# A change to a kernel

A Trainium2 kernel in Tile. Each change is traced through the code before it is run; then its result is given, and at the end why.

## The inputs

From the reference program:

~~~python
D_MODEL = 1024
BATCH = 1
SEQ = 512
DEPTH = 1
GRID_W = 64
CTX_LEN = 256
N_DA_HEADS = 4
DA_HEAD_DIM = 64
DA_V_DIM = 2 * DA_HEAD_DIM
QK_WIDTH = N_DA_HEADS * 2 * DA_HEAD_DIM
ATTN_WIDTH = N_DA_HEADS * DA_V_DIM
N_FOURIER_GROUPS = 4
FOURIER_GROUP_DIM = 128
FOURIER_WIDTH = N_FOURIER_GROUPS * FOURIER_GROUP_DIM
MIX_WIDTH = ATTN_WIDTH + FOURIER_WIDTH
IN_PROJ_WIDTH = 2 * QK_WIDTH + ATTN_WIDTH + FOURIER_WIDTH
ROPE_THETA = 10000.0
ROPE_AXIS_DIM = DA_HEAD_DIM // 2
Q_BLOCK = 128
N_GROUPS = 4
EXPERTS_PER_GROUP = 8
N_EXPERTS = N_GROUPS * EXPERTS_PER_GROUP
TOP_K = 2
D_EXPERT = 512
MOE_BLOCK = 128
N_MOD = 6
EPS = 1e-6
DEPTH_2 = 2
N_MIXERS = 2
N_A_LAYERS = (DEPTH_2 + 1) // 2
N_B_LAYERS = DEPTH_2 // 2
NORM_EPS = 1e-5
D_FF = 4 * D_MODEL
S5_WIDTH = D_MODEL
S5_GROUP = 16
S5_GROUPS = S5_WIDTH // S5_GROUP
S5_STATE = 64
S5_CHUNK = 128
S5_DT_MIN = 0.001
S5_DT_MAX = 0.1
M2_D_INNER = 2 * D_MODEL
M2_HEADDIM = 64
M2_HEADS = M2_D_INNER // M2_HEADDIM
M2_GROUPS = 4
def setup_inputs(seed=0):
    out = dict(first_inputs(seed))
    for name, value in second_inputs(seed + 1).items():
        if name != "x":
            out[name + "_2"] = value
    return out
def setup_inputs(seed=0):
    import zlib
    import numpy as np
    out = dict(_drawn_inputs(seed))
    spreads = {}
    factors = {'g_mix_norm': 8.0,
     'g_ffn_norm': 4.646,
     'lambda_q1': 8.0,
     'lambda_k1': 8.0,
     'lambda_q2': 2.842,
     'lambda_k2': 48.416,
     'g_subln': 8.0,
     'b_router_group': 8.0,
     'b_router_expert': 8.0,
     'g_final': 2.722,
     'norm_mix_g_2': 8.578,
     's5_lambda_re_2': 64.0,
     's5_lambda_im_2': 49.832,
     's5_log_dt_2': 58.072,
     's5_b_re_2': 64.0,
     's5_b_im_2': 64.0,
     's5_c_re_2': 64.0,
     's5_c_im_2': 64.0,
     's5_b_glu_2': 29.921,
     'm2_conv_b_2': 41.829,
     'm2_d_2': 200.0,
     'm2_norm_g_2': 28.311,
     'norm_mlp_g_2': 4.136}
    for name, (base, spread) in spreads.items():
        noise = np.random.default_rng([zlib.crc32(name.encode()), seed]).standard_normal(out[name].shape)
        drawn = base * np.exp(spread * noise) if base else spread * noise
        out[name] = jnp.asarray(drawn.astype(out[name].dtype))
    for name, factor in factors.items():
        out[name] = (out[name] * factor).astype(out[name].dtype)
    return out
~~~

## The kernel

This version passes the check below. Parts that the changes do not touch are left out, as marked.

~~~python
import math
from contextlib import ExitStack
import numpy as np
import concourse.bass as bass
import concourse.tile as tile
from concourse import mybir
F32 = mybir.dt.float32
F32R = mybir.dt.float32r
BF = mybir.dt.bfloat16
I32 = mybir.dt.int32
AF = mybir.ActivationFunctionType
ALU = mybir.AluOpType
# ... lines 13 to 15 left out
ADD, SUB, MUL, MAX, MIN = ALU.add, ALU.subtract, ALU.mult, ALU.max, ALU.min
EQ, GE, GT, LE, LT = ALU.is_equal, ALU.is_ge, ALU.is_gt, ALU.is_le, ALU.is_lt
D = 1024
# ... lines 19 to 21 left out
def const_tables():
# ... lines 23 to 36 left out
    axis, i, half = d // 32, d % 16, (d % 32) // 16
    ang = (pos[:, axis] * inv[i][None, :]).astype(f).astype(np.float64).T
    t["rope"] = np.stack([np.cos(ang), np.where(half == 0, -1.0, 1.0)[:, None] * np.sin(ang)], 1).astype(f)
# ... lines 40 to 46 left out
INPUTS = [
# ... lines 48 to 53 left out
    "m2_w_out_2", "final_norm_g_2",
# ... lines 55 to 59 left out
        self.t, self.at, self.o = t, {}, 0
    def tile(self, shape, dt, tag=None, name=None):
        n = int(np.prod(shape[1:]))
        if tag not in self.at:
            self.at[tag] = self.o
            self.o += n
            assert self.o <= self.t.shape[1]
        o = self.at[tag]
        v = self.t[0:shape[0], o:o + n]
        if dt != F32:
            v = v.bitcast(dt)
        if len(shape) == 2:
            return v
        nm = "abcd"[:len(shape) - 1]
        return v.rearrange("p (%s) -> p %s" % (" ".join(nm), " ".join(nm)), **dict(zip(nm, shape[1:])))
class Build:
# ... lines 76 to 79 left out
        self.line = self.pinned = None
# ... lines 81 to 91 left out
    def psum_s(self, shape=(128, 512), name="s"):
# ... lines 93 to 95 left out
    def raw(self, src, shape, name="w", q=None):
        w = self.rawp.tile(list(shape), F32, tag="raw", name=name)
# ... lines 98 to 109 left out
    def pin(self, i):
        if self.pinned:
            if self.line is not True:
# ... lines 113 to 122 left out
    def wunits(self, w2d, r0, c0, K=8, nc_=256, wp=None):
        kn = self.ucap // nc_
        for k0 in range(0, K, kn):
            n = min(kn, K - k0)
            r = r0 + k0 * 128
            src = w2d[r:r + n * 128, c0:c0 + nc_].rearrange("(k p) n -> p k n", p=128)
# ... lines 129 to 132 left out
    def gemm_T(self, w2d, r0, c0, rhs, n=512, K=8, nm=2, units=None):
        outs = [[self.psum(name="pt") for _ in range(nm)] for _ in rhs]
        units = units or list(self.wunits(w2d, r0, c0, K, nm * 128))
# ... lines 136 to 143 left out
    def gemm_halves(self, w2d, c0, outs, rhs):
        for k0 in (0, 4):
            units = list(self.wunits(w2d, k0 * 128, c0, 4, 256))
# ... lines 147 to 151 left out
    def gemm_tok(self, w2d, c0, lhs, npair, parts=((0, 8),)):
# ... lines 153 to 155 left out
        for r, K in parts:
            units = [(r // 128 + k, h, l) for k, h, l in self.wunits(w2d, r, c0, K, 256)]
# ... lines 158 to 163 left out
    def rsqrt_small(self, v, shape, pool, name):
        nc = self.nc
        T = lambda dt, n: pool.tile(list(shape), dt, tag=name + n, name=name + n)
# ... lines 167 to 235 left out
    def ada_two(self, w2d, n, pool):
        nc = self.nc
        w = pool.tile([128, 8, 512], F32, tag="w", name="adaw")
        for k0 in (0, 4):
            nc.sync.dma_start(w[:, k0:k0 + 4],
                              w2d[k0 * 128:(k0 + 4) * 128, n * 512:(n + 1) * 512].rearrange("(k p) n -> p k n", p=128))
        return w
    def ada_two_sum(self, w):
        nc = self.nc
        pt = self.psum_z(name="ada")
# ... lines 246 to 249 left out
        sb = self.tp.tile([128, 512], F32, tag="ada", name="adasb")
        nc.scalar.activation(sb, pt, AF.Copy)
        return sb
    def ada_cols(self, w2d, c, n):
        nc = self.nc
        acc = self.adap.tile([128, 512], F32, tag="acc", name="adaacc", bufs=2)
        for k in range(8):
            w = self.adap.tile([128, 512], F32, tag="w", name="adaw", bufs=3)
            nc.sync.dma_start(w, w2d[k * 128:(k + 1) * 128, n * 512:(n + 1) * 512])
            ck = self.sil[:, c * 16 + k:c * 16 + k + 1]
            if k == 0:
                nc.vector.tensor_scalar(acc, w, ck, None, op0=MUL)
            else:
                nc.vector.scalar_tensor_tensor(acc, w, ck, acc, op0=MUL, op1=ADD)
        return self.split(acc, (128, 512), self.adap, name="acc")
    def ada_list(self, items):
        nc = self.nc
        todo = []
        def total(acc, b, pt, dst, bias):
            for j in range(2):
                i = nc.tensor.matmul(pt, self.row1[:, 3 - b:7 - b], acc[j], start=(b == 0 and j == 0), stop=(b == 3 and j == 1),
# ... lines 271 to 280 left out
        for w2d, c, n0, dst, bias in items:
            pt = None
            for b in range(4):
                acc = self.ada_cols(w2d, c, n0 + b)
                if b == 0:
                    pt = self.psum_z((4, 512), name="ada")
                todo.append((acc, b, pt, dst, bias))
                yield
                if len(todo) == 2:
                    total(*todo.pop(0))
        for x in todo:
            total(*x)
    def ada_quads(self, items, tile, total):
        nc = self.nc
        for w2d, c, n0, nb, dst, bias in items:
            pt = self.psum_z(name="ada")
            for b in range(nb):
                for k0 in (0, 4):
                    for hf in range(2):
# ... lines 300 to 302 left out
                        nc.sync.dma_start(w, w2d[k0 * 128:(k0 + 4) * 128, c0:c0 + 256].rearrange("(k p) n -> p k n", p=128))
# ... lines 304 to 309 left out
            acc = total()
            nc.scalar.activation(acc, pt, AF.Copy)
            pc = self.psum_z((128, 4, 4), name="pac")
            for q in range(4):
                nc.tensor.matmul(pc[:, q], acc[:, q * 128:(q + 1) * 128], self.selc, start=True, stop=True,
# ... lines 315 to 321 left out
    def row_bcast(self, dst, col):
        nc = self.nc
        for k4 in range(2):
            pt = self.psum((128, 4, 128), name="prow")
            for k in range(4):
                nc.tensor.transpose(pt[:, k], col[:, 4 * k4 + k:4 * k4 + k + 1].to_broadcast([128, 128]), self.ident)
            nc.scalar.activation(dst[:, k4 * 512:(k4 + 1) * 512], pt.rearrange("p k q -> p (k q)"), AF.Copy)
    def pre(self):
        nc, a, tc = self.nc, self.a, self.tc
        wp = self.wp
# ... lines 332 to 334 left out
        mod = tp.tile([128, 16, 2], F32, tag="mod", name="mod")
# ... lines 336 to 363 left out
        def modulated(hf):
            for n in (hf, 2 + hf):
                sb = self.ada_two_sum(w[n])
                pt = self.pst.tile([128, 4, 2], F32, tag="t", name="pcol")
                for q in range(4):
                    nc.tensor.matmul(pt[:, q], sb[:, q * 128:(q + 1) * 128], self.selc[:, 0:2], start=True, stop=True,
                                     skip_group_check=True)
                nc.vector.tensor_tensor(mod[:, n * 4:n * 4 + 4], pt,
                                        self.col["bada"][:, n * 4:n * 4 + 4, None].to_broadcast([128, 4, 2]), op=ADD)
            f = slice(4 * hf, 4 * hf + 4)
            nc.vector.tensor_copy(sh[:, :, f], mod[:, 4 * hf:4 * hf + 4, :].rearrange("p k j -> p j k"))
            nc.vector.tensor_scalar(sc[:, :, f], mod[:, 8 + 4 * hf:12 + 4 * hf, :].rearrange("p k j -> p j k"), 1.0, None, op0=ADD)
            nc.vector.tensor_tensor(sc[:, :, f], sc[:, :, f], self.col["g_mix"][:, None, f].to_broadcast([128, 2, 4]), op=MUL)
# ... lines 377 to 417 left out
        at = self.pool(cx, "attn", 2, side="right")
# ... lines 419 to 435 left out
        with tc.high_priority(offset=-200):
# ... lines 437 to 470 left out
        for n in range(4):
            cs = slice(n * 256, n * 256 + 256)
            for t2, pt in enumerate(self.gemm_tok(w_out, n * 256, lhs, 2, ((512, 4), (0, 2)))):
                o = tp.tile([128, 2, 256], F32, tag="ada", name="o")
                nc.vector.tensor_tensor(o, pt, g1[:, None, cs].to_broadcast([128, 2, 256]), op=MUL)
# ... lines 476 to 478 left out
        pt = self.psum_z((16, 128), name="psp")
# ... lines 480 to 493 left out
        nc.vector.tensor_tensor(wrs, wr, sc2[:, :, None].to_broadcast([128, 8, 36]), op=MUL)
        pt = self.psum_z((128, 36), name="pct")
        for k in range(8):
            nc.tensor.matmul(pt, sh2[:, k:k + 1].to_broadcast([128, 128]), wr[:, k], start=(k == 0), stop=(k == 7))
        nc.vector.tensor_tensor(br, pt, br, op=ADD)
# ... lines 499 to 501 left out
        for n in range(4):
# ... lines 503 to 508 left out
            for t2 in range(2):
                ts_ = slice(2 * t2, 2 * t2 + 2)
                o = tp.tile([128, 2, 256], F32, tag="ada", name="o")
                nc.vector.tensor_tensor(o, pt[:, ts_], g1[:, None, cs].to_broadcast([128, 2, 256]), op=MUL)
# ... lines 513 to 530 left out
        for nm, c in (("lgg", slice(0, 4)), ("lge", slice(4, 36))):
            w = c.stop - c.start
            l = tp.tile([128, 4, w], F32, tag=nm, name=nm, bufs=1)
            nc.vector.tensor_tensor(l, plg[:, :, c], rs[:, :, None].to_broadcast([128, 4, w]), op=MUL)
            nc.vector.tensor_tensor(l, l, br[:, None, c].to_broadcast([128, 4, w]), op=ADD)
            lg.append(l)
# ... lines 537 to 555 left out
        self.side = self.ada_quads(ada0[1:], lambda: self.rawp.tile([128, 4, 256], F32, tag="raw", name="adaw"),
                                   lambda: self.nrm.tile([128, 512], F32, tag="sq", name="adaacc"))
        return mod0
    def fourier(self, hh, hl, tp):
        nc, a = self.nc, self.a
        tab = []
        for eo in range(2):
            tab.append(self.raw(a["dft_n"][:, eo].rearrange("p b c n -> p (b c) n"), (128, 4, 256), name="dft"))
        small = self.rawp.tile([128, 2, 512], F32, tag="raw", name="fsm")
# ... lines 565 to 615 left out
        self.at = tp
# ... lines 617 to 659 left out
    def attention(self, h, v, mix):
        nc, tp = self.nc, self.at
        q, kk = self.qq[h], self.kk[h]
        T = lambda n, sh: tp.tile(list(sh), F32, tag=n, name=n)
        on = T("on", [128, 4, 128])
# ... lines 665 to 707 left out
        pt = psT((128, 512), "pmix")
# ... lines 709 to 713 left out
    def exp_acc(self, x, shape, pool, name):
        nc = self.nc
        T = lambda n, dt=F32: pool.tile(list(shape), dt, tag=name + n, name=name + n)
# ... lines 717 to 736 left out
    def router(self, lg, tp):
        nc, a, g = self.nc, self.a, self.g
        tt, ts, stt, red = nc.vector.tensor_tensor, nc.vector.tensor_scalar, nc.vector.scalar_tensor_tensor, nc.vector.tensor_reduce
        T = lambda n, sh: tp.tile(list(sh), F32, tag="r_" + n, name="r_" + n)
        gm, gs, t1, io = T("gm", (128, 4, 1)), T("gs", (128, 4, 1)), T("t1", (128, 4, 4)), T("io", (128, 4, 32))
        gl, el = lg
        b4 = lambda x, n: x.to_broadcast([128, 4, n])
        iota32 = self.iota[:, None, 0:32].to_broadcast([128, 4, 32])
        iota4 = self.iota[:, None, 0:4].to_broadcast([128, 4, 4])
# ... lines 746 to 757 left out
        stt(mc[0], oh.rearrange("p t g -> p (t g)")[:, :, None].to_broadcast([128, 16, 8]), -3.0e38, mc[1], op0=MUL, op1=ADD)
# ... lines 759 to 775 left out
        for s in range(3):
            nc.tensor.matmul(pp[:, s + 1:4], self.ones_b, A[:, s:s + 1].to_broadcast([128, 3 - s, 32]), start=False,
# ... lines 778 to 798 left out
    def one_hot(self, oh, places):
        ne = oh.shape[2]
        self.nc.vector.tensor_tensor(oh, self.places[:, None, None, :].to_broadcast([128, 4, ne, 64]),
                                     places[:, :, :, None].to_broadcast([128, 4, ne, 64]), op=EQ)
# ... lines 803 to 816 left out
    def moe(self):
# ... lines 818 to 823 left out
        last = (id(wu), 1, 1)
        ahead = {last: part(wu, 1, 1, nc.gpsimd)}
        ahead.update({(id(w), kh, i): part(w, i, kh) for w in (wg, wu) for kh in range(2) for i in range(2)
                      if (id(w), kh, i) != last})
# ... lines 828 to 830 left out
        def part_d(e, hf, w=None):
            if w is None:
# ... lines 833 to 840 left out
        with ExitStack() as cx:
# ... lines 842 to 859 left out
            nxt = prepare(0)
# ... lines 861 to 867 left out
            for st in range(8):
                e0 = st * 4
                oh2, xg = nxt
                if st < 7:
                    nxt = prepare(st + 1)
                for pr in range(2):
                    eA = e0 + 2 * pr
                    so = pr * 128
                    quarters = [(nxt[1], nxt[0], 256, (k, k + 2)) for k in range(0, 8, 2)] if st < 7 else []
                    quarters = quarters[2 * pr:2 * pr + 2] if st else quarters[:4 * pr]
                    G, U = gu("G"), gu("U")
                    for w, pt in ((wg, G), (wu, U)):
                        for kh in range(2):
                            if eA == 0 and w is wg:
                                self.gather(xg, oh2, 256, (4 * kh, 4 * kh + 4))
                            ws = [part(w, eA + i, kh) if eA else ahead.pop((id(w), kh, i)) for i in range(2)]
# ... lines 884 to 891 left out
                            if (w is wg) and kh == 0:
# ... lines 893 to 910 left out
                    half = len(quarters) // 2
                    for q in quarters[:half]:
# ... lines 913 to 920 left out
                    for q in quarters[half:]:
# ... lines 922 to 928 left out
                    for kh in range(2):
                        ws = [ahead.pop((id(wd), kh, i)) if eA == 0 and (id(wd), kh, i) in ahead else
# ... lines 931 to 960 left out
    def moe_overflow(self, ws):
# ... lines 962 to 964 left out
        with ExitStack() as cx:
            op = self.pool(cx, "over", 1)
            T = lambda n, sh, dt=F32: op.tile(list(sh), dt, tag="o_" + n, name="o_" + n)
            w, on = T("w", (128, 32)), T("on", (128, 32))
            nb, cum, ni = self.plan
            cur, ei = T("cur", (128, 1)), T("ei", (128, 1), I32)
            ec, base = T("ec", (128, 1)), T("base", (128, 1))
            nc.vector.memset(cur, 0.0)
            n = nc.values_load(ni[0:1, 0:1], min_val=0, max_val=16)
            with tc.For_i(0, n, 1):
                ts(w, cum, cur, None, op0=LE)
# ... lines 976 to 981 left out
                tt(base, cur, base, op=SUB)
                ts(base, base, 1.0, 64.0, op0=ADD, op1=MUL)
                ts(base, base, 1.0, None, op0=ADD)
                ts(cur, cur, 1.0, None, op0=ADD)
                sel = T("sel", (128, 4, 32))
                pl, gt = T("pl", (128, 4, 1)), T("gt", (128, 4, 1))
                onb = on[:, None, :].to_broadcast([128, 4, 32])
# ... lines 989 to 994 left out
                tt(oh, self.iota[:, None, :].to_broadcast([128, 4, 64]), pl.to_broadcast([128, 4, 64]), op=EQ)
# ... lines 996 to 1043 left out
    def end_first(self, scale):
# ... lines 1045 to 1078 left out
        return sg, self.token_bcast(r[:, 1], self.psum_s), self.token_bcast(r[:, 0], self.psum_s)
    def mods2_list(self, layer, mod):
        return [(self.a["ada_w_2"][layer], 1, n, mod[:, n * 4:n * 4 + 16],
                 self.col["bada%d" % layer][:, n * 4:n * 4 + 16]) for n in (0, 4, 8)]
    def mods2_scale(self, layer, mod, o, nm):
        self.nc.vector.scalar_tensor_tensor(mod[:, o:o + 8], mod[:, o:o + 8], 1.0, self.col["%s%d" % (nm, layer)], op0=ADD, op1=MUL)
    def rstd(self, n, ts_=range(4)):
        nc, acc, pool = self.nc, self.acc, self.nrm
        ps = self.psum_s((128, len(ts_)), name="pss")
        for i, t in enumerate(ts_):
            nc.tensor.matmul(ps[:, i:i + 1], acc[:, t * 128:(t + 1) * 128], self.ones[:, 0:1], start=True, stop=True,
                             skip_group_check=True)
        v = pool.tile([128, len(ts_)], F32, tag="nv", name="nv")
        nc.vector.tensor_scalar(v, ps, 1.0 / n, 1e-5, op0=MUL, op1=ADD)
        return self.rsqrt_small(v, (128, len(ts_)), pool, "nr")
    def rstd_bcast(self, n, ts_=range(4)):
        return self.token_bcast(self.rstd(n, ts_), self.psum_s)
    def token_bcast(self, r, psum=None):
        bc = (psum or self.psum)(name="bc")
        for t in range(r.shape[1]):
            self.nc.tensor.transpose(bc[:, t * 128:(t + 1) * 128], r[:, t:t + 1].to_broadcast([128, 128]), self.ident)
        return bc
    def sumsq(self, src, k, c=slice(0, 512)):
        nc = self.nc
        if k == 0:
            if c.start == 0:
                self.acc = self.nrm.tile([128, 512], F32, tag="acc", name="acc", bufs=1)
            nc.scalar.activation(self.acc[:, c], src[:, c], AF.Square)
        else:
            sq = self.nrm.tile([128, 512], F32, tag="sq", name="sq")[:, c]
            nc.scalar.activation(sq, src[:, c], AF.Square)
            nc.vector.tensor_tensor(self.acc[:, c], self.acc[:, c], sq, op=ADD)
    def norm_view(self, scale, shift, view, bc):
        nc, x = self.nc, self.x
        hh, hl = self.B(dt=F32R, name="hh"), self.B(dt=F32R, name="hl")
        for k in range(8):
            t = self.nrm.tile([128, 512], F32, tag="sq", name="t")
            nc.vector.scalar_tensor_tensor(t, x[:, k], scale[:, k:k + 1], bc, op0=MUL, op1=MUL)
# ... lines 1117 to 1121 left out
    def norm_half(self, hh, hl, scale, shift, th, bc):
        nc, x = self.nc, self.x
        c = self.half(th)
        for k in range(8):
            t = self.nrm.tile([128, 512], F32, tag="sq", name="t")[:, c]
            nc.vector.scalar_tensor_tensor(t, x[:, k, c], scale[:, k:k + 1], bc, op0=MUL, op1=MUL)
            h, l = hh[:, k, c], hl[:, k, c]
            nc.scalar.activation(h, t, AF.Identity, bias=shift[:, k:k + 1])
            yield nc.vector.scalar_tensor_tensor(l, t, shift[:, k:k + 1], h.bitcast(F32), op0=ADD, op1=SUB)
    def half(self, th):
        return slice(256 * th, 256 * th + 256)
    def halves(self, w2d, r0, c0, rhs, w=128, nm=2, K=8):
        units = list(self.wunits(w2d, r0, c0, K, w * nm, self.bw))
        def f(th, outs, start):
            c = self.half(th)
            for m, o in enumerate(outs):
                ms = slice(w * m, w * m + w)
                for k, h, l in units:
                    i = self.mm3(o, (h[:, ms], l[:, ms]), [v[:, c] for v in rhs[k]], k == 0 and start[m], k == K - 1)
            return i
        return f
    def boundary(self, last, scale, shift, w2d, blocks):
        tc = self.tc
        self.at_k = {1: [3], 4: [0, 1, 3, 6]}
        hh, hl = self.B(dt=F32R, name="hh"), self.B(dt=F32R, name="hl")
        hx = [(hh[:, k], hl[:, k]) for k in range(8)]
        with ExitStack() as cx:
            self.bw = self.pool(cx, "bw", 6, side="right")
            rstd = lambda th: self.rstd_bcast(D, range(2 * th, 2 * th + 2))[:, 0:256]
            products, rest = last()
            for i, f in enumerate(products):
                rest[i](0, f(0))
            bc = rstd(0)
            ps = [f(1) for f in products]
            n = len(ps)
            for k, iv in enumerate(self.norm_half(hh, hl, scale, shift, 0, bc)):
                for i in range(n):
                    if k == (self.at_k[n][i]):
                        with tc.issue_after(iv.ins):
                            rest[i](1, ps[i])
            fs = [self.halves(w2d, 0, c0, hx, w, nm) for c0, w, nm, _ in blocks]
            outs = [[al((w, 512), name="pt") for _ in range(nm)] for _, w, nm, al in blocks]
            for th in range(2):
                for i, (f, os_) in enumerate(zip(fs, outs)):
                    ip = f(th, [o[:, self.half(th)] for o in os_], [th == 0] * len(os_))
                    if th == 0 and i == 0:
                        with tc.issue_after(ip.ins):
                            bc = rstd(1)
                if th == 0:
                    for _ in self.norm_half(hh, hl, scale, shift, 1, bc):
                        pass
        return hx, outs
    def mlp_first(self, layer, mod, last):
        return self.boundary(last, mod[:, 32:40], mod[:, 24:32], self.a["mlp_w1_2"][layer],
                             [(256 * u, 128, 2, self.psum) for u in range(2)])
    def mlp(self, layer, mod, pool, hx, first):
        nc, a, x = self.nc, self.a, self.x
        w1, w2 = a["mlp_w1_2"][layer], a["mlp_w2_2"][layer]
        for gq in range(8):
            ab = self.B((128, 2, 4, 512), F32R, name="ab")
            for u in range(2):
                if gq:
                    next(self.side, None)
                if gq:
                    (pts,) = self.gemm_T(w1, 0, gq * 512 + u * 256, [(hx, 512)])
                else:
                    pts = first[u]
                for m in range(2):
                    q = pool.tile([128, 512], F32, tag="t2", name="q")
                    r = pool.tile([128, 512], F32, tag="t2", name="r")
                    nc.scalar.activation(r, pts[m], AF.Relu)
                    nc.vector.tensor_tensor(q, r, r, op=MUL)
                    i = 2 * u + m
                    nc.scalar.activation(ab[:, 0, i], q, AF.Copy)
                    nc.vector.tensor_tensor(ab[:, 1, i], q, ab[:, 0, i].bitcast(F32), op=SUB)
            ax = [(ab[:, 0, k], ab[:, 1, k]) for k in range(4)]
            if gq == 7:
                return lambda: self.out_halves(w2, gq * 512, ax, mod[:, 40:48])
            for n in range(4):
                if gq:
                    next(self.side, None)
# ... lines 1203 to 1227 stand in the diff
        if last:
            self.sumsq(self.x[:, k], k, c)
    def finish(self, last):
        nc, x = self.nc, self.x
        o = self.B((128, 4, D), name="o")
        dst = self.out[0].rearrange("(t p) d -> p t d", p=128)
        for th in range(2):
            for f, g in zip(*last):
                g(th, f(th))
            c = self.half(th)
            for k in range(8):
                nc.vector.tensor_scalar(x[:, k, c], x[:, k, c], self.col["fin"][:, k:k + 1], None, op0=MUL)
            r = self.rstd(D, range(2 * th, 2 * th + 2))
            for t in range(2 * th, 2 * th + 2):
                for k4 in range(2):
                    pt = self.psum(name="pfin")
                    for k in range(4):
                        nc.tensor.transpose(pt[:, k * 128:(k + 1) * 128], x[:, k4 * 4 + k, t * 128:(t + 1) * 128], self.ident)
                    nc.scalar.activation(o[:, t, k4 * 512:(k4 + 1) * 512], pt, AF.Copy, scale=r[:, t - 2 * th:t - 2 * th + 1])
                nc.sync.dma_start(dst[:, t], o[:, t])
    def s5_tables(self, op, scr):
        nc, a = self.nc, self.a
        tt, ts, stt = nc.vector.tensor_tensor, nc.vector.tensor_scalar, nc.vector.scalar_tensor_tensor
        self.s5k = [self.dr.tile([8, 16, 15, 16], F32, name="s5k%d" % b) for b in range(8)]
        self.s5d = [[self.dr.tile([128, 1024], F32, name="s5d%d_0" % b), self.dr.tile([128, 1024], F32, name="s5d%d_1" % b),
                     self.dr.tile([128, 4, 256], F32, name="s5c%d" % b)] for b in range(8)]
        self.rho = self.g.tile([128, 64], F32, name="rho")
        Pw = [op.tile([128, 64, 8], F32, "s_P%d" % j) for j in range(2)]
        Qw = [op.tile([128, 64, 9], F32, "s_Q%d" % j) for j in range(2)]
        phc = op.tile([128, 6, 2, 32], F32, "s_phc")
        cf = op.tile([128, 2, 64], F32, "s_cf")
        self.s5_params(scr, Pw, Qw, phc, cf)
        z = scr.tile([8, 112], F32, "s_z")
        nc.vector.memset(z, 0.0)
        for b in range(8):
            nc.gpsimd.dma_start(self.s5k[b][:, :, 0:7, :].rearrange("g h q o -> g h (q o)"), z[:, None, :].to_broadcast([8, 16, 112]))
        return Pw, Qw, phc, cf
    def s5_params(self, sp, Pw, Qw, phc, cf):
        nc, a = self.nc, self.a
        tt, ts, stt = nc.vector.tensor_tensor, nc.vector.tensor_scalar, nc.vector.scalar_tensor_tensor
        T = lambda n, sh=(128, 64), dt=F32: sp.tile(list(sh), dt, tag="s_" + n, name="s_" + n)
        rows = T("rows", (64, 2, 2, 64))
        for i, nm in enumerate(("s5_lambda_re_2", "s5_lambda_im_2")):
            for d in range(2):
                nc.sync.dma_start(rows[:, i, d], a[nm][0])
        ldt = T("ldt")
        nc.sync.dma_start(ldt, bcast_rows(a["s5_log_dt_2"][0], 128))
        lr, li = T("lr"), T("li")
        for i, l in enumerate((lr, li)):
            pt = self.psum((128, 64), name="plam")
            nc.tensor.transpose(pt, rows[:, i].rearrange("g d p -> g (d p)"), self.ident[0:64, 0:64])
            nc.scalar.activation(l, pt, AF.Copy)
        dt, _ = self.exp_acc(ldt, (128, 64), sp, "s_e")
        al, th = T("al"), T("th")
        tt(al, lr, dt, op=MUL)
        tt(th, li, dt, op=MUL)
        er, em = self.exp_acc(al, (128, 64), sp, "s_e")
        k, r, r2, s, c = T("k"), T("r"), T("r2"), T("s"), T("c")
        ts(k, th, 1.0 / (2 * math.pi), 12582912.0, op0=MUL, op1=ADD)
        ts(k, k, 12582912.0, None, op0=SUB)
        p1 = 6.28125
        p2 = float(np.float32(2 * math.pi - p1))
        p2 = float(np.frombuffer((np.frombuffer(np.float32(p2).tobytes(), np.uint32) & np.uint32(0xFFFFF000)).tobytes(), np.float32)[0])
        p3 = 2 * math.pi - p1 - p2
        stt(r, k, -p1, th, op0=MUL, op1=ADD)
        stt(r, k, -p2, r, op0=MUL, op1=ADD)
        stt(r, k, -p3, r, op0=MUL, op1=ADD)
        ts(r, r, 0.5, None, op0=MUL)
        tt(r2, r, r, op=MUL)
        def poly(dst, cs):
            ts(dst, r2, cs[0], cs[1], op0=MUL, op1=ADD)
            for q in cs[2:]:
                tt(dst, dst, r2, op=MUL)
                ts(dst, dst, q, None, op0=ADD)
        f = math.factorial
        poly(s, [(-1) ** i / f(2 * i + 1) for i in range(6, 0, -1)])
        tt(s, s, r2, op=MUL)
        stt(s, s, 1.0, r, op0=ADD, op1=MUL)
        poly(c, [(-1) ** i / f(2 * i) for i in range(7, -1, -1)])
        sn, cm, cn = T("sn"), T("cm"), T("cn")
# ... lines 1308 to 1351 left out
        def powers(o, n):
            done = 1
            step = 0
            while done < n:
                cnt = min(done, n - done)
                so, do = slice(0, cnt), slice(done, done + cnt)
                wr, wi = [pw[:, step, j, :, None].to_broadcast([128, 64, cnt]) for j in range(2)]
# ... lines 1359 to 1375 left out
    def s5_blocks(self, sp, Pw, Qw, phc, cf):
# ... lines 1377 to 1380 left out
        for hb in range(16):
# ... lines 1382 to 1403 left out
            br, bi = [cf[:, j, None, gs, None].to_broadcast([128, 2, 4, 16]) for j in range(2)]
# ... lines 1405 to 1410 left out
            for dst, W, src, n in ((pbv, Pw, Bb, 8), (m3, Qw, Cd, 9)):
                w = [W[j][:, gs, :, None].to_broadcast([128, 4, n, 16]) for j in range(2)]
                x = [src[:, j, :, None, :].to_broadcast([128, 4, n, 16]) for j in range(2)]
# ... lines 1414 to 1425 left out
            tt(dd, dd, self.ident[0:16, None, 0:16].to_broadcast([16, 4, 16]), op=MUL)
# ... lines 1427 to 1438 left out
    def s5_phases(self, sp, phc, b2):
# ... lines 1440 to 1446 left out
        for lv in range(6):
            n = 1 << lv
            so, do = slice(0, n), slice(n, 2 * n)
            wr, wi = [phc[:, lv, j, gs, None].to_broadcast([128, 8, n]) for j in range(2)]
# ... lines 1451 to 1463 left out
    def s5(self, mod, pool, scale, bc, bcx):
# ... lines 1465 to 1468 left out
        hh, hl = self.norm_view(scale, mod[:, 0:8], view, bc)
# ... lines 1470 to 1476 left out
        T = lambda n, **k: pool.tile([128, 8, 64], F32, tag=k.pop("tag", n), name=n, **k)
        lo, hi = slice(0, 64), slice(64, 128)
        n1, n0 = slice(1, 64), slice(0, 63)
        def prepare(b):
# ... lines 1481 to 1494 left out
            pt = self.psum_s((128, 4, 128), name="pU")
# ... lines 1496 to 1503 left out
        def scan(b, U, m1, m2, m3, ct, sf):
            G = self.psum_s((128, 8, 64), name="pG")
# ... lines 1506 to 1516 left out
            for i in range(2):
                g0 = 32 * i + 4 * b
                nc.scalar.activation(rho[:, 4 * i:4 * i + 4, 1:64], self.rho[:, g0:g0 + 4, None].to_broadcast([128, 4, 63]), AF.Copy)
# ... lines 1520 to 1530 left out
        def outputs(b, U, sv, m1, m3):
            y = self.psum_s((128, 4, 128), name="pY")
            for i in range(4):
                for w, m in ((U, m1), (sv, m3)):
                    for hf in range(2):
                        g = hf * 4 + i
                        nc.tensor.matmul(y[hf * 64:hf * 64 + 64, i], w[:, g], m[:, g], start=(w is U), stop=(w is sv),
# ... lines 1538 to 1543 left out
        def features(b):
            for c in (b // 2, 4 + b // 2):
                hs = slice(64 * (c // 4), 64 * (c // 4) + 64)
                pt = self.psum_s((128, 8, 64), name="pgT")
# ... lines 1548 to 1571 left out
        w0 = [self.rawp.tile([128, 2, 2, 256], F32, tag="raw", name="w") for _ in range(4)]
# ... lines 1573 to 1599 left out
        def glu(n, c, pv, pg):
            for m in range(2):
                i = 2 * n + m
                sg = self.nrm.tile([128, 512], F32, tag="sq", name="sg")[:, c]
                nc.scalar.activation(sg, pg[m], AF.Sigmoid, bias=bg[:, 8 + i:9 + i])
                nc.vector.scalar_tensor_tensor(sg, pv[m], bg[:, i:i + 1], sg, op0=ADD, op1=MUL)
                self.residual(i, sg, mod[:, 16 + i:17 + i], c=c)
# ... lines 1607 to 1609 left out
        for i, c in enumerate(cols):
            cur, units = units, list(self.wunits(wglu, 0, cols[i + 1])) if i < 3 else None
            ps = (ps if i % 2 else []) + self.gemm_T(wglu, 0, c, [(gx, 512)], units=cur)
# ... lines 1613 to 1618 left out
        self.mods2_scale(0, mod, 32, "nmlp")
        def left():
            fs = [self.halves(wglu, 0, c0 + 768, gx) for c0 in (0, D)]
            def products(th):
                ps = []
                for f in fs:
                    pt = self.psum((128, 2, 256), name="pt")
                    ps.append([pt[:, 0], pt[:, 1]])
                    f(th, ps[-1], [True, False])
                return ps
            return [products], [lambda th, ps: glu(3, self.half(th), *ps)]
        return left
    def ssd_first(self, mod, last):
        return self.boundary(last, mod[:, 8:16], mod[:, 0:8], self.a["m2_w_in_2"][0], [(5120, 32, 1, self.psum_s)] +
                             [(2048 + (16 + 4 * i) * 128, 128, 1, self.psum) for i in range(2)])
    def ssd(self, mod, pool, hx, first):
# ... lines 1635 to 1651 left out
        def decays():
# ... lines 1653 to 1656 left out
            pt = self.psum_s((128, 4, 32), name="pcT")
# ... lines 1658 to 1674 left out
            stt(e, dtT, -1.0, al[:, None, :].to_broadcast([128, 4, 32]), op0=MUL, op1=MUL)
            yield
            pt = self.psum_s((128, 4, 32), name="pcs")
            nc.tensor.matmul(pt, self.le, e, start=True, stop=True)
            nc.vector.tensor_copy(csT, pt)
            pt = self.psum_s((32, 512), name="pcr")
# ... lines 1681 to 1684 left out
            pt = self.psum_s((128, 4, 32), name="pend")
            nc.tensor.matmul(pt, self.ident[:, 127:128].to_broadcast([128, 128]), csT, start=True, stop=True)
# ... lines 1687 to 1690 left out
        def conv(ch, pt, dst):
            acc = pool.tile([128, 512], F32, tag="t2", name="cacc")
            w = [self.col["convw%d" % k][:, ch:ch + 1] for k in range(4)]
            nc.scalar.activation(acc, pt, AF.Copy, scale=w[3])
            for k in range(1, 4):
                stt(acc[:, k:512], pt[:, 0:512 - k], w[3 - k], acc[:, k:512], op0=MUL, op1=ADD)
            nc.scalar.activation(dst, acc, AF.Silu, bias=self.col["convb"][:, ch:ch + 1])
# ... lines 1698 to 1716 left out
        def mix(g, BC, XZ, side):
# ... lines 1718 to 1720 left out
            pt = self.psum_s((128, 4, 128), name="pBk")
# ... lines 1722 to 1725 left out
            pt = self.psum_s((128, 4, 128), name="pcb")
            for c in range(4):
                nc.tensor.matmul(pt[:, c], BC[:, 0, blk(c)], BC[:, 1, blk(c)], start=True, stop=True, skip_group_check=True)
            tt(cb, pt, self.le[:, None, :].to_broadcast([128, 4, 128]), op=MUL)
# ... lines 1730 to 1733 left out
            for m in range(4):
                pt = self.psum_s((128, 4, 128), name="pxd")
                for c in range(4):
                    nc.tensor.transpose(pt[:, c], xs[:, m, blk(c)], self.ident)
                tt(xd[:, :, m * 128:(m + 1) * 128].rearrange("p c (h q) -> p c h q", q=64),
                   pt.rearrange("p c (h q) -> p c h q", q=64),
                   dtT[:, :, 8 * g + 2 * m:8 * g + 2 * m + 2, None].to_broadcast([128, 4, 2, 64]), op=MUL)
                if m % 2 and g < 3:
                    next(side, None)
            prev = pool.tile([128, 3, 512], F32, tag="prev", name="prev", bufs=1)
            for c in range(3):
                xdd = pool.tile([128, 512], F32, tag="t2", name="xdd")
                nc.gpsimd.tensor_tensor(p8(xdd), p8(xd[:, c]), dec[:, c, hs, None].to_broadcast([128, 8, 64]), op=MUL)
                pt = self.psum_s(name="pst")
                nc.tensor.matmul(pt, Bk[:, c], xdd, start=True, stop=True)
                if c == 0:
                    nc.scalar.activation(prev[:, 0], pt, AF.Copy)
                else:
                    tt(p8(prev[:, c]), p8(prev[:, c - 1]), cdec[:, c, hs, None].to_broadcast([128, 8, 64]), op=MUL)
                    tt(prev[:, c], prev[:, c], pt, op=ADD)
            if g == 3:
                yh = self.B((128, 8, 512), F32R, name="yh")
            for m in range(4):
                next(side, None)
                y = self.psum_s(name="py")
                src = csd[8 * g + 2 * m:8 * g + 2 * m + 2]
                bcs = pool.tile([128, 2, 512], F32, tag="bcs", name="bcs", bufs=3)
                nc.sync.dma_start(bcs, bass.AP(tensor=src.tensor, offset=src.offset, ap=[[0, 128], [512, 2], [1, 512]]))
                heads = []
                for j in range(2):
                    h = 8 * g + 2 * m + j
                    b = bcs[:, j]
                    ec = pool.tile([128, 384], F32, tag="ec", name="ec", bufs=3)
                    nc.scalar.activation(ec, b[:, 128:512], AF.Exp)
                    nc.gpsimd.tensor_tensor(ec, ec, BC[:, 1, 128:512], op=MUL)
                    L = b.rearrange("p (c q) -> p c q", c=4)
                    for c in range(4):
                        ts(L[:, c], L[:, c], csT[:, c, h:h + 1], 0.0, op0=SUB, op1=MIN)
                    nc.scalar.activation(L, L, AF.Exp)
                    tt(L, L, cb, op=MUL)
                    heads.append((L, ec, slice((2 * m + j) * 64, (2 * m + j) * 64 + 64)))
                for c in range(4):
                    for j, (L, ec, pc) in enumerate(heads):
                        nc.tensor.matmul(y[64 * j:64 * j + 64, blk(c)], xd[:, c, pc], L[:, c], start=(c == 0), stop=(c == 0),
                                         tile_position=(0, 64 * j), skip_group_check=True)
                    for j, (L, ec, pc) in enumerate(heads):
                        if c:
                            nc.tensor.matmul(y[64 * j:64 * j + 64, blk(c)], prev[:, c - 1, pc], ec[:, blk(c - 1)], start=False,
                                             stop=True, tile_position=(0, 64 * j), skip_group_check=True)
                stt(xs[:, m], xs[:, m], dcol[:, 4 * g + m:4 * g + m + 1], y, op0=MUL, op1=ADD)
                tt(sz[:, m], sz[:, m], xs[:, m], op=MUL)
                if g == 3:
                    gm = self.col["m2g"][:, 12 + m:13 + m]
                    nc.scalar.activation(yh[:, m], sz[:, m], AF.Copy, scale=gm)
                    stt(yh[:, 4 + m], sz[:, m], gm, yh[:, m].bitcast(F32), op0=MUL, op1=SUB)
                self.sumsq(sz[:, m], m)
            if g == 3:
                for _ in side:
                    pass
                return [(yh[:, k], yh[:, 4 + k]) for k in range(4)]
            bc = self.rstd_bcast(512)
            for _ in side:
                pass
            yh = pool.tile([128, 8, 512], F32R, tag="yh", name="yh", bufs=1)
            for m in range(4):
                t = pool.tile([128, 512], F32, tag="t2", name="t")
                stt(t, sz[:, m], self.col["m2g"][:, 4 * g + m:4 * g + m + 1], bc, op0=MUL, op1=MUL)
                nc.scalar.activation(yh[:, m], t, AF.Copy)
                tt(yh[:, 4 + m], t, yh[:, m].bitcast(F32), op=SUB)
            return [(yh[:, k], yh[:, 4 + k]) for k in range(4)]
        def out(g, yx):
            for n in range(4):
                (pts,) = self.gemm_T(a["m2_w_out_2"][0], g * 512, n * 256, [(yx, 512)], K=4)
                for m in range(2):
                    self.residual(2 * n + m, pts[m], mod[:, 16 + 2 * n + m:17 + 2 * n + m], False)
                yield
        def beside(g, XZ, yx, nxt):
            yield from gates(g, XZ)
            if g:
                yield from out(g - 1, yx)
            if nxt:
                yield from project(g + 1, *nxt)
        new = lambda: (pool.tile([128, 2, 512], F32, tag="BC", name="BC"), self.B((128, 8, 512), name="XZ"))
        cur, yx = new(), None
        dec_steps = decays()
        for _ in project(0, *cur):
            next(dec_steps, None)
        for g in range(4):
# ... lines 1822 to 1833 stand in the diff
            self.ucap = 1024
            self.ps = self.pool(c2, "psa", 2, space=PSUM)
            self.pss = self.pool(c2, "pss", 2, space=PSUM)
            self.pst = self.pool(c2, "pst", 1, space=PSUM)
            self.tp = self.pool(c2, "tp", 2)
            self.tp.tile([128, 56], F32, name="shift2", bufs=1)
            self.w_ctx, self.ada_ctx = ExitStack(), ExitStack()
            self.rawp = self.pool(self.w_ctx, "raws", 4)
            self.wp = self.pool(self.w_ctx, "wps", 2)
            self.adap = self.pool(self.ada_ctx, "adap", 2)
            m0 = self.pre()
        with ExitStack() as c2:
            self.ps = self.pool(c2, "psm", 2, space=PSUM)
            self.moe()
        self.ring_ctx.close()
        self.s5_ctx.close()
        self.ps = self.pool(self.ctx, "psa", 4, space=PSUM)
        self.pss = self.pool(self.ctx, "pss", 3, space=PSUM)
        self.ucap = 1024
        self.rawp = self.pool(self.ctx, "ring2", 6, side="right")
        self.wp = self.pool(self.ctx, "wp", 2, side="right")
        self.nrm = self.pool(self.ctx, "nrm", 3)
        with ExitStack() as c2:
            self.tp = self.pool(c2, "tp2", 2)
            sc = self.end_first(m0[:, 8:16])
        with ExitStack() as c2:
            sp = self.pool(c2, "s5", 4)
            self.tabp = self.pool(c2, "s5tab", 2)
            last = self.s5(m0, sp, *sc)
        hx = self.mlp_first(0, m0, last)
        m1 = self.g.tile([128, 48], F32, name="mod1")
        self.side = self.ada_list(self.mods2_list(1, m1))
        with ExitStack() as c2:
            mp = self.pool(c2, "mlp", 2)
            self.adap = self.pool(c2, "adap2", 2)
            last = self.mlp(0, m0, mp, *hx)
            for _ in self.side:
                pass
            self.mods2_scale(1, m1, 8, "nmix")
            self.mods2_scale(1, m1, 32, "nmlp")
        hx = self.ssd_first(m1, last)
        with ExitStack() as c2:
            last = self.ssd(m1, self.pool(c2, "ssd", 2), *hx)
        hx = self.mlp_first(1, m1, last)
        with ExitStack() as c2:
            last = self.mlp(1, m1, self.pool(c2, "mlp1", 2), *hx)
        with ExitStack() as c2:
            self.bw = self.pool(c2, "bw1", 4, side="right")
            self.finish(last())
def kernel(**inputs):
    import concourse.bacc as bacc
    from concourse.bass_utils import run_bass_kernel_spmd
    nc = bacc.Bacc("TRN2", target_bir_lowering=False, num_devices=1)
    arrays, aps = {}, {}
    host = {k: np.ascontiguousarray(inputs[k]) for k in INPUTS}
    host.update(const_tables())
    for name, v in host.items():
        arrays["in_" + name] = v
        aps[name] = nc.dram_tensor("in_" + name, v.shape, mybir.dt.from_np(v.dtype), kind="ExternalInput").ap()
    out = nc.dram_tensor("out_0", (1, S, D), F32, kind="ExternalOutput").ap()
    with tile.TileContext(nc) as tc:
        with ExitStack() as ctx:
            Build(tc, aps, out, ctx).program()
    r = run_bass_kernel_spmd(nc, [arrays], core_ids=[0])
    return r.results[0]["out_0"]
~~~

## The check

Each version is built for the chip and then run in the instruction-level simulator with its race detector on. The run must end, and the outputs must be finite and agree with the reference within bounds. A version can fail by a data race, a semaphore race, a deadlock, NaN or inf, wrong values, a read of memory that it has not written, or a refusal by the build. The simulator fills memory that was never written with NaN and refuses most reads of bytes that still belong to an earlier tile. Tile gives a tile its slot at its first write; tiles of one tag take their slots in the order in which the code first writes them, while other ready work may be reordered; a deadlock over slots is found when the kernel is built. The race detector takes semaphore waits and drains, with what follows from them, as order. Queue order serves between TensorE's matmuls and transposes, except in the row-tile case below; on another engine it does not order a compute instruction's write after an earlier compute instruction's read, whatever the distance. It also counts as data races, when nothing orders them, two engines on one PSUM bank and 32-partition quadrant, reads included; two matmuls from different row tiles of one tiling mode into one bank and quadrant; and two Pool instructions in which different Q7 cores both read or both write the same 16 partitions, the cores being counted from each operand's start partition. A wait on an engine's compute instruction covers its earlier compute instructions. Most reads of SBUF or PSUM bytes last written under another tensor's name are refused, padding included.

## Change 1, to the kernel above

~~~diff
--- before.py
+++ after.py
@@ -1203,25 +1203,38 @@
                 (pts,) = self.gemm_T(w2, gq * 512, n * 256, [(ax, 512)], K=4)
                 for m in range(2):
                     self.residual(2 * n + m, pts[m], mod[:, 40 + 2 * n + m:41 + 2 * n + m], False)
-    def out_halves(self, w2d, r0, yx, gate, factors=None):
+    def out_halves(self, w2d, r0, yx, gate, n_norm=0):
+        r, held = [], []
         fs = [self.halves(w2d, r0, n * 256, yx, K=4) for n in range(4)]
-        by = factors and factors()
-        def products(f):
+        def products(n):
             def g(th):
                 pt = self.psum((128, 2, 256), name="pt")
-                f(th, [pt[:, 0], pt[:, 1]], [True, False])
+                fs[n](th, [pt[:, 0], pt[:, 1]], [True, False])
+                if n_norm and th == 0 and n == 0:
+                    r.append(self.rstd(n_norm))
+                if n_norm and th == 0 and n == 1:
+                    by = self.nrm.tile([128, 512], F32, tag="acc", name="tokby", bufs=1)
+                    self.nc.scalar.activation(by, self.token_bcast(r[0], self.psum_s), AF.Copy)
+                    r.append(by)
                 return pt
             return g
+        def add(n, th, pt):
+            if n_norm:
+                t = self.nrm.tile([128, 512], F32, tag="sq", name="ptn").rearrange("p (m n) -> p m n", m=2)
+                self.nc.vector.tensor_tensor(t, pt, r[1][:, None, self.half(th)].to_broadcast([128, 2, 256]), op=MUL)
+                pt = t
+            for m in range(2):
+                self.residual(2 * n + m, pt[:, m], gate[:, 2 * n + m:2 * n + m + 1], c=self.half(th))
         def rest(n):
             def g(th, pt):
-                if by is not None:
-                    t = self.nrm.tile([128, 2, 256], F32, tag="sq", name="ptn")
-                    self.nc.vector.tensor_tensor(t, pt, by[:, None, self.half(th)].to_broadcast([128, 2, 256]), op=MUL)
-                    pt = t
-                for m in range(2):
-                    self.residual(2 * n + m, pt[:, m], gate[:, 2 * n + m:2 * n + m + 1], c=self.half(th))
+                if n_norm and th == 0 and n == 0:
+                    held.append(pt)
+                    return
+                if held:
+                    add(0, 0, held.pop())
+                add(n, th, pt)
             return g
-        return [products(f) for f in fs], [rest(n) for n in range(4)]
+        return [products(n) for n in range(4)], [rest(n) for n in range(4)]
     def residual(self, k, src, gate, last=True, c=slice(0, 512)):
         xs = self.x[:, k, c]
         self.nc.vector.scalar_tensor_tensor(xs, src, gate, xs, op0=MUL, op1=ADD)
@@ -1822,12 +1835,7 @@
             nxt = new() if g < 3 else None
             yx = mix(g, *cur, beside(g, cur[1], yx, nxt))
             cur = nxt
-        def factors():
-            bc = self.rstd_bcast(512)
-            sb = self.nrm.tile([128, 512], F32, tag="sq", name="bcs")
-            nc.scalar.activation(sb, bc, AF.Copy)
-            return sb
-        return lambda: self.out_halves(a["m2_w_out_2"][0], 3 * 512, yx, mod[:, 16:24], factors)
+        return lambda: self.out_halves(a["m2_w_out_2"][0], 3 * 512, yx, mod[:, 16:24], 512)
     def program(self):
         self.setup()
         with ExitStack() as c2:
~~~

### Trace

1. The diff, hunk by hunk.
   - `out_halves(..., n_norm=0)` replaces `factors=None`. `r` and `held` are Python lists. The early `by = factors and factors()` is removed.
   - `products(n)` wraps `fs[n]` and adds two pieces at `th == 0`. For `n == 0` it calls `self.rstd(n_norm)`, which uses a `pss` bank, tag `nv` and tags that begin with `nr`. For `n == 1` it makes a tile in pool `nrm` with `tag="acc"`, `name="tokby"`, `bufs=1`, written by a ScalarE copy of `token_bcast`.
   - `add(n, th, pt)` takes a `sq` tile `t`, multiplies `pt` by `r[1]`, then calls `residual` twice.
   - `rest(n)` holds back block 0 of half 0 and runs it ahead of block 1.
   - In `ssd`, `factors`, whose broadcast went to tag `sq`, is removed; 512 is passed instead.

2. The Python order. The caller is `boundary`: `for i, f in enumerate(products): rest[i](0, f(0))`.
   - Trip i=0: `f(0)` issues the matmuls for block 0, then `r.append(self.rstd(n_norm))`; `rest[0]` appends `pt` to `held` and returns.
   - Trip i=1: `f(0)` issues block 1, then writes `by`, so `r` has two entries; `rest[1]` pops `held`, calls `add(0, 0, pt0)`, then `add(1, 0, pt1)`.
   - Trips 2 and 3 call `add(2, 0)` and `add(3, 0)`.
   - Half 1: `rest[0](1, ps[0])` has `th == 1`, so it goes straight to `add(0, 1)`.

   Could `r[1]` be indexed before it exists? No: its append in `f(0)` of trip 1 precedes `rest[1]`.

3. Which sums does `rstd(512)` read? It reads `self.acc`. The last writes are in `mix` for g=3: `self.sumsq(sz[:, m], m)` for m=0..3, full width. In trip 0 no `residual` has run when `f(0)` calls `self.rstd(n_norm)`, because `rest[0]` is called only after `f(0)`, so `self.acc` is still the SSD accumulator. The values are the intended ones. This closes at `rest[i](0, f(0))`, where `f(0)` comes first.

4. Shapes and legality.
   - `rstd(512)` gives [128, 4], and `token_bcast` writes four blocks of 128 columns into one bank, as its loop over `r.shape[1]` shows. ScalarE copies that 512-wide fp32 bank to SBUF.
   - In `add`, `pt` is [128, 2, 256] in PSUM and `r[1][:, None, half].to_broadcast([128, 2, 256])` is in SBUF. That is one PSUM input on VectorE, which the Trainium skill's PSUM page allows.
   - `t` is a [128, 512] tile viewed as (2, 256), so `pt[:, m]` is 256 columns and matches `xs` for `c=half(th)`.

   The callers with `n_norm=0` skip all of this.

5. PSUM slots in half 0. `psa` has 4 buffers. Block 0 keeps its slot until trip 1, when `add(0, 0)` reads it, and block 1 takes a second slot. `rstd` and `token_bcast` draw from `pss` (3). With 4 slots for two waiting blocks, no shortage arises here.

6. The new tile's tag. `by = self.nrm.tile([128, 512], F32, tag="acc", name="tokby", bufs=1)` shares its tag with `self.acc = self.nrm.tile([128, 512], F32, tag="acc", name="acc", bufs=1)` in `sumsq`. One slot serves both, in the order of first writes.
   - The SSD accumulator A0 is first. Its last readers are the matmuls of `rstd(512)`.
   - `by` is second. Its first write is the ScalarE copy, which depends on `rstd(512)`; A0 is free by then. This handover is sound.
   - Third is whatever `sumsq` allocates next. When is that, and is `by` finished by then?

7. The next accumulator. `add(0, 0)` calls `self.residual(2 * n + m, ..., c=self.half(th))` with `last` left at its default of True. In `residual`, `if last: self.sumsq(self.x[:, k], k, c)`. For k=0 and `c = slice(0, 256)`, `c.start == 0` holds, so a new accumulator A1 in tag `acc` is made. Its first write is `nc.scalar.activation(self.acc[:, c], src[:, c], AF.Square)`. With one slot, that write needs `by` released.

8. When is `by` released? A tile is released after all its accessors. Those are the multiplies of `add(0..3, 0)` and also of `add(0..3, 1)`, since `self.half(th)` reads columns 256 to 511 of `by` in half 1. So A1's first write waits for the multiply of `add(3, 1)`.

9. Can the half 1 multiplies run before A1 is written? Two chains are tested.
   - `sq` slots. `nrm` was opened with 3 buffers, and no override appears for `sq`. First writes in code order: t(0,0), sq for k=1, t(1,0), sq for k=2, sq for k=3, t(2,0), and so on. The square for k=1 is read by `nc.vector.tensor_tensor(self.acc[:, c], self.acc[:, c], sq, op=ADD)`, which needs A1 written, and those for k=2 and k=3 likewise. The t tiles can be freed, but the three squares for k=1, 2, 3 then hold all three slots, and t(2,0) gets none. So `add(2, 0)` never multiplies, nor does anything after it in the tag, including every t of half 1.
   - The norm between halves. `bc = rstd(0)` reads A1 through its matmuls, and `norm_half(..., bc)` multiplies by `bc`. Then `with tc.issue_after(iv.ins): rest[i](1, ps[i])` places the VectorE instructions of half 1 behind a VectorE instruction that needs `bc`. So `add(i, 1)` follows A1 by this edge as well.

10. The cycle is closed: A1's first write waits for the release of `by`; that release waits for `add(3, 1)`; `add(3, 1)` waits for `sq` slots held by squares that wait for A1, and also for `norm_half`, which waits for A1. Could reordering escape it? First writes within tag `sq` and within tag `acc` keep code order, and the second chain is data plus an explicit edge. Neither depends on the schedule.

11. Did the earlier version have this wait? Its broadcast `sb` lay in tag `sq`, occupying one of three slots through both halves and leaving two to rotate; A1 only followed A0, whose readers had ended. The change of tag is what ties A1 to `by`.

12. Weighing. Indices, shapes, the held block and the first handover of the `acc` slot close. The fault is the single `acc` slot, asked for by `sumsq` at k=0 of half 0 while `by` still has readers in half 1. It is met on every schedule when slots are allotted, so no run is reached in which data could go wrong. The forecast is a slot deadlock found by the build.

Verdict before the run: it deadlocks (chance of passing: 3 in 100).

### Result

The version deadlocked.

~~~text
DeadlockException: Deadlock detected!
Tile wh_16839 (needed by I-16841, InstActivation from kernel.py::107) is waiting for a slot of tag 'wh' (without tag= or offset=, a tile's tag is its name) of pool 'wp' (bufs=2); all of that tag's slots are held by wh_16771, wh_16805.
Tile acc_16186 (needed by I-16187, InstActivation from kernel.py::1106) is waiting for a slot of tag 'acc' (without tag= or offset=, a tile's tag is its name) of pool 'nrm' (bufs=1); all of that tag's slots are held by tokby_16176.
Tile ptn_16227 (needed by I-16228, InstTensorTensor from kernel.py::1224) is waiting for a slot of tag 'sq' of pool 'nrm' (bufs=3); all of that tag's slots are held by sq_16189, sq_16195, sq_16199.
Tile pt_16344 (needed by I-16345, InstMatmult from kernel.py::120) is waiting for a slot of tag 'a' of pool 'psa' (bufs=4); all of that tag's slots are held by pt_16202, pt_16237, pt_16294, pt_16319.
Tile w_17054 (needed by I-17055, InstDMACopy from kernel.py::98) is waiting for a slot of tag 'raw' of pool 'ring2' (bufs=6); all of that tag's slots are held by w_16837, w_16871, w_16906, w_16912, w_16980, w_16986.
If the tiles on a line above must be live at the same time, raise bufs= for their tag or give some of them another tag.
  line 1902, in kernel: with tile.TileContext(nc) as tc:
~~~

## Trying a fix

Steps 7 to 10 found this: acc_16186 waits on tokby_16176 in the single acc slot, while sq_16189, sq_16195 and sq_16199 keep ptn_16227 waiting. The broadcast needs a slot outside tag acc; tag sq, which held it before, needs no added space.

~~~diff
--- before.py
+++ after.py
@@ -1214,5 +1214,5 @@
                     r.append(self.rstd(n_norm))
                 if n_norm and th == 0 and n == 1:
-                    by = self.nrm.tile([128, 512], F32, tag="acc", name="tokby", bufs=1)
+                    by = self.nrm.tile([128, 512], F32, tag="sq", name="tokby")
                     self.nc.scalar.activation(by, self.token_bcast(r[0], self.psum_s), AF.Copy)
                     r.append(by)
~~~

The new accumulator then waits only for the SSD accumulator, whose last readers precede the broadcast. In tag sq the broadcast is first written ahead of every ptn, so two of three slots rotate, in the same code order as the passing version. No space is added. The remaining risk is the held block's order in psa and pss, which counts as small: four slots serve two waiting blocks. Chance of passing: 92 in 100.

The patched version passed the check.

The passing run confirms that tag `sq` can hold the broadcast through both halves; the patched version was not run on a chip. The patch cures the fault and keeps the held block and the later `rstd`. It gives up one of three `sq` slots until the multiply of `add(3, 1)`. The cause's "needs a slot outside tag acc" is too strong: the message also offers raising `bufs=`, though this was not tried.

## Why change 1 failed

The rule, from the message, is that a tile waits until a slot of its tag is free; a single slot therefore cannot serve two tiles when a use of the earlier one has to wait, through data, a slot of another tag or an order edge, for the later one to be written. Before the change, `sb` stood in tag `sq`, so the next accumulator waited only for the SSD accumulator to leave the slot.

On a chip. The build stops while the instructions are being ordered, so no program exists and nothing reaches a chip.

The trace in hindsight. The forecast was right. Steps 7 to 9 decided it, and the message shows both waits that they predict, in tag `acc` and in tag `sq`. The pass of the patched version fits step 11: with the broadcast in `sq`, two rotating slots suffice.

Three points rested on left-out lines or inference. The three slots of `sq` were inferred from the pool's `bufs`, which the message confirms. The body of `self.psum` is left out, so that it draws on `psa` was inferred; the message shows a `pt` tile waiting on `psa` with its four slots held. The body of `self.psum_s` is left out too, so that `rstd` and `token_bcast` draw on `pss` (step 5) was inferred, and the message does not show it. Step 9's second chain, through `issue_after`, is not separately shown by the message.

To carry over. When a tile moves into a tag, find the allocation that will need its slot, which with `bufs=1` is the next one of that tag. Check that every use of the moved tile can finish before that allocation is written, following waits through data, slots of other tags and order edges. Here the reads of `by` from `add(2, 0)` on could not finish before the accumulator that `residual` opens in half 0 was written.
